# A change to a kernel

A Trainium2 kernel in Tile. Each change is traced through the code before it is run; then its result is given, and at the end why.

## The inputs

From the reference program:

~~~python
D_MODEL = 1024
BATCH = 1
SEQ = 512
DEPTH = 2
CHUNK = 64
Q_BLOCK = 128
PLE_DIM = 256
D_FF = 2816
EPS = 1e-6
SSD_HEADS = 16
SSD_HEAD_DIM = 64
D_SSM = SSD_HEADS * SSD_HEAD_DIM
SSD_GROUPS = 2
SSD_HEADS_PER_GROUP = SSD_HEADS // SSD_GROUPS
SSD_STATE = 128
CONV_WIDTH = 4
CONV_DIM = D_SSM + 2 * SSD_GROUPS * SSD_STATE
MLA_HEADS = 8
QK_NOPE_DIM = 128
QK_ROPE_DIM = 64
V_HEAD_DIM = 128
Q_LORA_RANK = 384
KV_LORA_RANK = 256
D_MLA = MLA_HEADS * V_HEAD_DIM
D_MIX = D_SSM + D_MLA
ROPE_THETA = 10000.0
IN_WIDTHS = (D_SSM, CONV_DIM, SSD_HEADS, Q_LORA_RANK, KV_LORA_RANK, QK_ROPE_DIM)
D_IN_PROJ = D_SSM + CONV_DIM + SSD_HEADS + Q_LORA_RANK + KV_LORA_RANK + QK_ROPE_DIM
kernel_name = "hybrid_ssd_mla_macaron_ple"
~~~

The reference program's inputs, by name, type and shape:

~~~text
x: float32 [1, 512, 1024]
p: float32 [2, 1, 512, 256]
positions: int32 [1, 512]
ffn1_norm: float32 [2, 1024]
ffn1_w_in: float32 [2, 1024, 5632]
ffn1_w_out: float32 [2, 2816, 1024]
mix_norm: float32 [2, 1024]
w_in_mix: float32 [2, 1024, 3280]
conv_w: float32 [2, 4, 1536]
conv_b: float32 [2, 1536]
dt_bias: float32 [2, 16]
a_log: float32 [2, 16]
d_skip: float32 [2, 16]
ssd_norm: float32 [2, 1024]
q_a_norm: float32 [2, 384]
w_q_b: float32 [2, 384, 1536]
kv_a_norm: float32 [2, 256]
w_kv_b: float32 [2, 256, 2048]
w_out_mix: float32 [2, 2048, 1024]
ffn2_norm: float32 [2, 1024]
ffn2_w_in: float32 [2, 1024, 5632]
ffn2_w_out: float32 [2, 2816, 1024]
ple_norm: float32 [2, 1024]
w_ple_gate: float32 [2, 1024, 1024]
w_ple_proj: float32 [2, 256, 1024]
final_norm: float32 [1024]
~~~

## The kernel

This version passes the check below. Parts that the changes do not touch are left out, as marked.

~~~python
from collections import deque
from contextlib import ExitStack
import concourse.bass as bass
import concourse.tile as tile
from concourse import mybir
from concourse._compat import with_exitstack
from concourse.masks import make_identity
F32 = mybir.dt.float32
F32R = mybir.dt.float32r
BF16 = mybir.dt.bfloat16
I32 = mybir.dt.int32
AF = mybir.ActivationFunctionType
ALU = mybir.AluOpType
AX = mybir.AxisListType
P = 128
T = 512
NC4 = T // P
D = 1024
KD = D // P
FF = 2816
KF = FF // P
EPS = 1e-6
HS = 16
DSSM = 1024
CONV = 1536
QL = 384
KVL = 256
HM = 8
O_XBC = 1024
O_DT = O_XBC + CONV
O_QA = O_DT + HS
O_KV = O_QA + QL
O_KR = O_KV + KVL
SCALE = 192.0 ** -0.5
NEG = -1e30
NSLOT = 76
NRAW = 3
NW = 3
LOOK_DMA = 5
LOOK_SPLIT = 2
TWO_PI = 6.283185307179586
# ... lines 42 to 44 left out
class _Buf:
    __slots__ = ("ap", "tag", "pool")
    def __init__(self, ap, tag, pool):
        self.ap, self.tag, self.pool = ap, tag, pool
    def __getitem__(self, k):
        return self.ap[k]
    @property
    def f(self):
        return self.ap if self.ap.dtype == F32 else self.ap.bitcast(F32)
class _Slots:
    def __init__(self, pool, n, prefix):
        self.pool, self.free, self.n, self.low = pool, deque(f"{prefix}{i}" for i in range(n)), 0, n
    def get(self, dt=F32, shape=(P, T)):
        assert self.free, "no buffer is free"
        tag = self.free.popleft()
        self.low = min(self.low, len(self.free))
        self.n += 1
        return _Buf(self.pool.tile(list(shape), dt, tag=tag, name=f"{tag}_{self.n}"), tag, self)
    def put(self, *bufs):
        for b in bufs:
            self.free.append(b.tag)
@with_exitstack
def kernel_body(ctx: ExitStack, tc: tile.TileContext, a: dict, out: bass.AP):
    nc = tc.nc
    L = a["ffn1_norm"].shape[0]
    const = ctx.enter_context(tc.tile_pool(name="const", bufs=1))
    slots = _Slots(ctx.enter_context(tc.tile_pool(name="slots", bufs=1)), NSLOT, "s")
    banks = _Slots(
        ctx.enter_context(tc.tile_pool(name="banks", bufs=1, space=bass.MemoryType.PSUM)), 8, "b"
    )
    p_raw = ctx.enter_context(tc.tile_pool(name="p_raw", bufs=NRAW))
    p_hi = ctx.enter_context(tc.tile_pool(name="p_hi", bufs=NW))
    p_lo = ctx.enter_context(tc.tile_pool(name="p_lo", bufs=NW))
    small = ctx.enter_context(tc.tile_pool(name="small", bufs=2))
    def S(dt=F32, shape=(P, T)):
        return slots.get(dt, shape)
    def B(shape=(P, T)):
        return banks.get(F32, shape)
    uid = [0]
    def sm(tag, shape, dt=F32, bufs=None):
        uid[0] += 1
        return small.tile(list(shape), dt, tag=tag, name=f"{tag}_{uid[0]}", bufs=bufs)
    mm = nc.tensor.matmul
    tr = nc.tensor.transpose
    V = nc.vector
    A = nc.scalar
    G = nc.gpsimd
    units = []
    def unit(key, nk, cols, *loads):
        units.append((key, nk, cols, loads))
    def kview(w, k0, nk, c0, n):
        return w[k0 * P:(k0 + nk) * P, c0:c0 + n].rearrange("(k p) f -> p k f", p=P)
    def plan_ffn(i, nm, w_in, w_out):
        for f in range(KF):
            unit((i, nm, "g", f), KD, P, (None, kview(w_in, 0, KD, f * P, P)))
            unit((i, nm, "u", f), KD, P, (None, kview(w_in, 0, KD, FF + f * P, P)))
        for m in range(KD):
            for k0 in range(0, KF, 8):
                nk = min(8, KF - k0)
                unit((i, nm, "o", m, k0), nk, P, (None, kview(w_out, k0, nk, m * P, P)))
    def plan_in(i, key, c0):
        unit((i, key), KD, P, (None, kview(a["w_in_mix"][i], 0, KD, c0, P)))
    def plan_z(i, g):
        for k0 in range(0, KD, 2):
            unit((i, "z", g, k0), 2, 512, (None, kview(a["w_in_mix"][i], k0, 2, g * 512, 512)))
    def plan_qk(i, h):
        unit((i, "qn", h), 3, P, (None, kview(a["w_q_b"][i], 0, 3, h * 192, P)))
        unit((i, "kn", h), 2, P, (None, kview(a["w_kv_b"][i], 0, 2, h * 256, P)))
    def plan_rv(i, q):
        wq = a["w_q_b"][i].rearrange("(k p) (h e) -> p k h e", p=P, e=192)
        unit((i, "qr", q), 3, 256,
             *[((k, h), wq[:, k, 4 * q + h, 128:192]) for k in range(3) for h in range(4)])
        wk = a["w_kv_b"][i].rearrange("(k p) (h e) -> p k h e", p=P, e=256)
        unit((i, "v", q), 2, 512,
             *[((k, None), wk[:, k, 4 * q:4 * q + 4, 128:256]) for k in range(2)])
    def plan_so(i, m):
        unit((i, "so", m), 8, P, (None, kview(a["w_out_mix"][i], 0, 8, m * P, P)))
    def plan_mo(i, q, m2):
        unit((i, "mo", q, m2), 4, 256, (None, kview(a["w_out_mix"][i], 8 + 4 * q, 4, m2 * 256, 256)))
    def plan_layer(i):
        plan_ffn(i, "f1", a["ffn1_w_in"][i], a["ffn1_w_out"][i])
        w = a["w_in_mix"][i]
        unit((i, "dr"), KD, 80,
             (slice(0, 16), kview(w, 0, KD, O_DT, HS)), (slice(16, 80), kview(w, 0, KD, O_KR, 64)))
        for j in (8, 9, 10, 11):
            plan_in(i, ("x", j), O_XBC + j * P)
        for j in range(4):
            plan_in(i, ("x", j), O_XBC + j * P)
        plan_z(i, 0)
        for j in range(4, 8):
            plan_in(i, ("x", j), O_XBC + j * P)
        plan_z(i, 1)
        for j in range(3):
            plan_in(i, ("q", j), O_QA + j * P)
        for j in range(2):
            plan_in(i, ("kv", j), O_KV + j * P)
        plan_rv(i, 0)
        plan_qk(i, 0)
        plan_qk(i, 1)
        for m in range(8):
            plan_so(i, m)
            if m == 1:
                plan_qk(i, 2)
            if m == 3:
                plan_qk(i, 3)
        plan_rv(i, 1)
        plan_qk(i, 4)
        plan_qk(i, 5)
        for m2 in range(4):
            plan_mo(i, 0, m2)
            if m2 == 0:
                plan_qk(i, 6)
                plan_qk(i, 7)
        for m2 in range(4):
            plan_mo(i, 1, m2)
        plan_ffn(i, "f2", a["ffn2_w_in"][i], a["ffn2_w_out"][i])
        for m in range(KD):
            unit((i, "pg", m), KD, P, (None, kview(a["w_ple_gate"][i], 0, KD, m * P, P)))
            unit((i, "pp", m), 2, P, (None, kview(a["w_ple_proj"][i], 0, 2, m * P, P)))
    for i in range(L):
        plan_layer(i)
    loaded, split = [], []
    def load_one():
        key, nk, cols, loads = units[len(loaded)]
        raw = p_raw.tile([P, 1024], F32, tag="raw", name=f"raw{len(loaded)}")
        v = raw[:, :nk * cols].rearrange("p (k f) -> p k f", k=nk)
        for where, src in loads:
            if where is None:
                dst = v
            elif isinstance(where, slice):
                dst = v[:, :, where]
            else:
                k, h = where
                if h is None:
                    dst = v[:, k].rearrange("p (h e) -> p h e", h=4)
                else:
                    dst = v[:, k, h * 64:(h + 1) * 64]
            nc.sync.dma_start(out=dst, in_=src)
        loaded.append((raw, nk, cols))
    def split_one():
        j = len(split)
        while len(loaded) <= j:
            load_one()
        raw, nk, cols = loaded[j]
        n = nk * cols
        hi = p_hi.tile([P, 1024], F32R, tag="hi", name=f"hi{j}")
        lo = p_lo.tile([P, 1024], F32R, tag="lo", name=f"lo{j}")
        A.copy(hi[:, :n], raw[:, :n])
        V.tensor_tensor(lo[:, :n], raw[:, :n], hi[:, :n].bitcast(F32), op=ALU.subtract)
        loaded[j] = None
        split.append((hi[:, :n].rearrange("p (k f) -> p k f", k=nk),
                      lo[:, :n].rearrange("p (k f) -> p k f", k=nk)))
    taken = [0]
    def weights(key):
        j = taken[0]
        assert units[j][0] == key, (units[j][0], key)
        taken[0] += 1
        while len(loaded) < min(j + 1 + LOOK_DMA, len(units)):
            load_one()
        while len(split) < min(j + 1 + LOOK_SPLIT, len(units)):
            split_one()
        got, split[j] = split[j], None
        return got
    ident = const.tile([P, P], F32, name="ident")
    make_identity(nc, ident)
    ones = const.tile([P, P], F32, name="ones")
    V.memset(ones, 1.0)
    half = const.tile([P, 16], F32, name="half")
    V.memset(half, -0.5)
    x0 = []
    for q in range(4):
        s0, s1 = S(), S()
        for hf, s in enumerate((s0, s1)):
            nc.sync.dma_start(
                out=s.ap.rearrange("p (c f) -> p c f", c=NC4),
                in_=a["x"][0, :, (2 * q + hf) * P:(2 * q + hf + 1) * P].rearrange("(c p) f -> p c f", p=P))
        x0 += [s0, s1]
    vecs = []
    VR = {"ffn1_norm": 0, "mix_norm": 8, "ffn2_norm": 16, "ple_norm": 24, "conv_b": 32, "conv_w": 44,
          "q_a_norm": 92, "kv_a_norm": 95, "final": 97}
    for i in range(L):
        vr = const.tile([P, P], F32, name=f"vr{i}")
        if i == 0:
            V.memset(vr, 0.0)
        else:
            G.memset(vr, 0.0)
        for nm, n in (("ffn1_norm", 8), ("mix_norm", 8), ("ffn2_norm", 8), ("ple_norm", 8), ("conv_b", 12),
                      ("q_a_norm", 3), ("kv_a_norm", 2)):
            A.dma_start(out=vr[VR[nm]:VR[nm] + n, :], in_=a[nm][i].rearrange("(k p) -> k p", p=P))
        A.dma_start(out=vr[44:92, :], in_=a["conv_w"][i].rearrange("w (j p) -> (w j) p", p=P))
        A.dma_start(out=vr[97:105, :], in_=a["final_norm"].rearrange("(k p) -> k p", p=P))
        vecs.append(vr)
    hb = []
    for i in range(L):
        row = {}
        for nm in ("dt_bias", "a_log", "d_skip"):
            t = const.tile([P, HS], F32, name=f"{nm}{i}")
            A.dma_start(out=t, in_=a[nm][i:i + 1, :].to_broadcast([P, HS]))
            row[nm] = t
        hb.append(row)
    inv = const.tile([P, 32], F32, name="inv")
    A.dma_start(out=inv, in_=a["rope_inv"][0:1, :].to_broadcast([P, 32]))
    pos_i = const.tile([4, P], I32, name="pos_i")
    A.dma_start(out=pos_i, in_=a["positions"].rearrange("b (c p) -> (b c) p", p=P))
    tri = const.tile([P, P], F32, name="tri")
    stri = const.tile([P, P], F32, name="stri")
    G.affine_select(out=tri, in_=ones, compare_op=ALU.is_ge, fill=0.0, base=0, pattern=[[1, P]],
                    channel_multiplier=-1)
    G.affine_select(out=stri, in_=ones, compare_op=ALU.is_gt, fill=0.0, base=0, pattern=[[-1, P]],
                    channel_multiplier=1)
    stri_r = const.tile([P, P], F32R, name="stri_r")
    V.tensor_copy(stri_r, stri)
    mk_l = const.tile([P, P], BF16, name="mk_l")
    mk_r = const.tile([P, P], BF16, name="mk_r")
    G.memset(mk_l, 0.0)
    G.memset(mk_r, 0.0)
    G.memset(mk_l[0:1, 0:64], 1.0)
    G.memset(mk_r[0:1, 64:128], NEG)
    vec = []
    for i in range(L):
        t = const.tile([P, P], F32, name=f"vec{i}")
        vec.append(t)
    def make_vec(i):
        b = B()
        tr(b[:, :P], vecs[i], ident)
        A.copy(vec[i], b[:, :P])
        banks.put(b)
    def vcol(i, nm, k):
        c = VR[nm] + k
        return vec[i][:, c:c + 1]
    def acc_wx(b, w, X, k0=0, first=True, last=True, cs=slice(None)):
        hi, lo = w
        nk = hi.shape[1]
        for kk in range(nk):
            xh, xl = X[k0 + kk]
            st, en = first and kk == 0, last and kk == nk - 1
            mm(b, lhsT=hi[:, kk, cs], rhs=xh, start=st, stop=False)
            mm(b, lhsT=hi[:, kk, cs], rhs=xl, start=False, stop=False)
            mm(b, lhsT=lo[:, kk, cs], rhs=xh, start=False, stop=en)
    def acc_xw(b, w, kk, xp, c, first, last):
        hi, lo = w
        xh, xl = xp
        cs = slice(c * P, (c + 1) * P)
        mm(b, lhsT=xh[:, cs], rhs=hi[:, kk], start=first, stop=False)
        mm(b, lhsT=xl[:, cs], rhs=hi[:, kk], start=False, stop=False)
        mm(b, lhsT=xh[:, cs], rhs=lo[:, kk], start=False, stop=last)
    def halves(src, hi, lo):
        A.copy(hi, src)
        V.tensor_tensor(lo, src, hi.bitcast(F32), op=ALU.subtract)
    class Norm:
        def __init__(self, n, gain=None, dim=D):
            self.n, self.gain, self.dim, self.k, self.X, self.acc = n, gain, dim, 0, [], None
        def add(self, src, operand=True):
            k = self.k
            self.k += 1
            if operand:
                hi, lo = S(F32R), S(F32R)
                w = self.gain(k)
                A.activation(hi.ap, src, AF.Copy, scale=w)
                V.scalar_tensor_tensor(out=lo.ap, in0=src, scalar=w, in1=hi.f, op0=ALU.mult, op1=ALU.subtract)
                self.X.append((hi, lo))
            else:
                y = S()
                A.activation(y.ap, src, AF.Copy, scale=self.gain(k))
                self.X.append(y)
            if self.acc is None:
                self.acc = S()
                A.activation(self.acc.ap, src, AF.Square)
            else:
                sq = S()
                A.activation(sq.ap, src, AF.Square)
                V.tensor_tensor(self.acc.ap, self.acc.ap, sq.ap, op=ALU.add)
                slots.put(sq)
        @property
        def ops(self):
            return [(h.ap, l.ap) for h, l in self.X]
        def stats(self, prior=None):
            b = B()
            bv = b.ap.rearrange("p (c e) -> p c e", c=8)
            for c in range(NC4):
                mm(bv[:, c, :], lhsT=self.acc[:, c * P:(c + 1) * P], rhs=ones[:, :64], start=True, stop=True)
            slots.put(self.acc)
            v = sm("nv", [P, NC4], bufs=4)
            if prior is None:
                V.tensor_scalar(v, bv[:, 0:NC4, 0], 1.0 / self.dim, EPS, op0=ALU.mult, op1=ALU.add)
            else:
                r2 = sm("nr2", [P, NC4], bufs=4)
                V.tensor_tensor(r2, prior, prior, op=ALU.mult)
                V.tensor_tensor(v, bv[:, 0:NC4, 0], r2, op=ALU.mult)
                V.tensor_scalar(v, v, 1.0 / self.dim, EPS, op0=ALU.mult, op1=ALU.add)
            banks.put(b)
            r = sm("nr", [P, NC4], bufs=6)
            G.tensor_tensor(r, v, half[:, :NC4], op=ALU.pow)
            if prior is not None:
                r3 = sm("nr", [P, NC4], bufs=6)
                V.tensor_tensor(r3, r, prior, op=ALU.mult)
                r = r3
            self.r = r
        def spread(self):
            b = B()
            for c in range(NC4):
                tr(b[:, c * P:(c + 1) * P], self.r[:, c:c + 1].to_broadcast([P, P]), ident)
            self.rb = S()
            A.copy(self.rb.ap, b.ap)
            banks.put(b)
        def drop(self):
            for h, l in self.X:
                slots.put(h, l)
            if self.rb is not None:
                slots.put(self.rb)
        rb = None
    def gain(i, nm):
        return lambda k: vcol(i, nm, k)
    h = []
    def ffn(i, nm, norm, nxt):
        hid = []
        def evac(bg, bu):
            g, u = S(), S()
            V.tensor_tensor(g.ap, bg.ap, norm.rb.ap, op=ALU.mult)
            banks.put(bg)
            A.activation(g.ap, g.ap, AF.Silu)
            V.tensor_tensor(u.ap, bu.ap, norm.rb.ap, op=ALU.mult)
            banks.put(bu)
            V.tensor_tensor(g.ap, g.ap, u.ap, op=ALU.mult)
            slots.put(u)
            hi, lo = S(F32R), S(F32R)
            halves(g.ap, hi.ap, lo.ap)
            slots.put(g)
            hid.append((hi, lo))
        X = norm.ops
        held = []
        for f in range(KF):
            bg, bu = B(), B()
            acc_wx(bg.ap, weights((i, nm, "g", f)), X)
            if f == 1:
                norm.spread()
            acc_wx(bu.ap, weights((i, nm, "u", f)), X)
            if f == 0:
                norm.stats()
            held.append((bg, bu))
            if f >= 1:
                for pair in held:
                    evac(*pair)
                held = []
        norm.drop()
        H = [(p.ap, q.ap) for p, q in hid]
        for m in range(KD):
            b = B()
            for k0 in range(0, KF, 8):
                acc_wx(b.ap, weights((i, nm, "o", m, k0)), H, k0, k0 == 0, k0 + 8 >= KF)
            V.scalar_tensor_tensor(out=h[m].ap, in0=b.ap, scalar=0.5, in1=h[m].ap, op0=ALU.mult, op1=ALU.add)
            banks.put(b)
            nxt.add(h[m].ap)
        for p, q in hid:
            slots.put(p, q)
    cos2 = const.tile([P, NC4, 2, 32], F32, name="cos2")
    sin2 = const.tile([P, NC4, 2, 32], F32, name="sin2")
    def rope_tables():
        pf = sm("pf", [4, P], bufs=1)
        V.tensor_copy(pf, pos_i)
        b = B()
        tr(b[:, 0:4], pf, ident[0:4, 0:4])
        post = sm("post", [P, 4], bufs=1)
        V.tensor_copy(post, b[:, 0:4])
        banks.put(b)
        s = S()
        ang, n, r, w = (s[:, k * 128:(k + 1) * 128] for k in range(4))
        for c in range(NC4):
            V.tensor_scalar(ang[:, c * 32:(c + 1) * 32], inv, post[:, c:c + 1], None, op0=ALU.mult)
        big = 12582912.0
        V.tensor_scalar(n, ang, 1.0 / TWO_PI, big, op0=ALU.mult, op1=ALU.add)
        V.tensor_scalar(n, n, big, None, op0=ALU.subtract)
        V.scalar_tensor_tensor(out=r, in0=n, scalar=-C1, in1=ang, op0=ALU.mult, op1=ALU.add)
        V.scalar_tensor_tensor(out=r, in0=n, scalar=-C2, in1=r, op0=ALU.mult, op1=ALU.add)
        V.scalar_tensor_tensor(out=r, in0=n, scalar=-C3, in1=r, op0=ALU.mult, op1=ALU.add)
        V.tensor_scalar(r, r, 3.1415925, -3.1415925, op0=ALU.min, op1=ALU.max)
        rv = r.rearrange("p (c e) -> p c e", c=NC4)
        A.activation(sin2[:, :, 0, :], rv, AF.Sin)
        A.activation(w, r, AF.Sin, scale=0.5)
        V.tensor_scalar(sin2[:, :, 1, :], sin2[:, :, 0, :], -1.0, None, op0=ALU.mult)
        V.tensor_tensor(w, w, w, op=ALU.mult)
        wv = w.rearrange("p (c e) -> p c e", c=NC4)
        V.tensor_scalar(cos2[:, :, 0, :], wv, -2.0, 1.0, op0=ALU.mult, op1=ALU.add)
        V.tensor_copy(cos2[:, :, 1, :], cos2[:, :, 0, :])
        slots.put(s)
    def rotate(src, cosv, sinv, n):
        t1, t2 = S(), S()
        v1 = t1[:, :n * 64].rearrange("p (n e) -> p n e", n=n)
        v2 = t2[:, :n * 64].rearrange("p (n e) -> p n e", n=n)
        V.tensor_tensor(v1, src, cosv, op=ALU.mult)
        V.tensor_tensor(v2, src, sinv, op=ALU.mult)
        G.tensor_tensor(v1[:, :, 0:32], v1[:, :, 0:32], v2[:, :, 32:64], op=ALU.add)
        G.tensor_tensor(v1[:, :, 32:64], v1[:, :, 32:64], v2[:, :, 0:32], op=ALU.add)
        slots.put(t2)
        return t1, v1
    def merge(dense, sparse, every):
        due = every
        for dt in dense:
            due -= dt
            while sparse is not None and due <= 0:
                due += every
                if next(sparse, None) is None:
                    sparse = None
        if sparse is not None:
            for _ in sparse:
                pass
    def mixer(i, norm, nxt):
        X = norm.ops
# ... lines 453 to 456 left out
        def in_group(key):
            b = B()
            acc_wx(b.ap, weights((i, key)), X)
            return b
# ... lines 461 to 466 left out
        def conv_a(j, b):
            x, y = S(), S()
            V.tensor_tensor(x.ap, b.ap, norm.rb.ap, op=ALU.mult)
            banks.put(b)
            wc = lambda t: vcol(i, "conv_w", t * 12 + j)
            A.activation(y.ap, x.ap, AF.Identity, bias=vcol(i, "conv_b", j), scale=wc(3))
            for s in (1, 2, 3):
                V.scalar_tensor_tensor(out=y[:, s:], in0=x[:, :T - s], scalar=wc(3 - s), in1=y[:, s:],
                                       op0=ALU.mult, op1=ALU.add)
            slots.put(x)
            A.activation(y.ap, y.ap, AF.Silu)
            return y
# ... lines 479 to 491 left out
        def over_c(t):
            return t[:, None, :].to_broadcast([P, NC4, HS])
        s16 = [P, NC4, HS]
        z0 = sm("d_z", s16)
        V.tensor_tensor(z0, dv[:, :, 0:16], over_c(hrow["dt_bias"]), op=ALU.add)
        mx = sm("d_m", s16)
        V.tensor_scalar(mx, z0, 0.0, None, op0=ALU.max)
        V.scalar_tensor_tensor(out=z0, in0=z0, scalar=0.0, in1=mx, op0=ALU.min, op1=ALU.subtract)
        e = sm("d_e", s16)
        A.activation(e, z0, AF.Exp)
        eA = sm("d_a", [P, HS])
        A.activation(eA, hrow["a_log"], AF.Exp)
        u = sm("d_u", s16)
        V.tensor_scalar(u, e, 1.0, None, op0=ALU.add)
        ln = sm("d_l", s16)
        A.activation(ln, u, AF.Ln)
        V.scalar_tensor_tensor(out=e, in0=u, scalar=1.0, in1=e, op0=ALU.subtract, op1=ALU.subtract)
        V.reciprocal(u, u)
        V.tensor_tensor(e, e, u, op=ALU.mult)
        V.tensor_tensor(ln, ln, e, op=ALU.subtract)
        dt = sm("d_dt", s16)
        V.tensor_tensor(dt, ln, mx, op=ALU.add)
        dA = sm("d_dA", s16)
        V.tensor_scalar(eA, eA, -1.0, None, op0=ALU.mult)
        V.tensor_tensor(dA, dt, over_c(eA), op=ALU.mult)
        dAh, dAl = sm("d_dAh", s16, F32R), sm("d_dAl", s16, F32R)
        halves(dA, dAh, dAl)
# ... lines 519 to 523 left out
        b = B()
        for k, tm in enumerate((tri, stri, ones)):
            mm(b[:, k * 64:(k + 1) * 64], lhsT=tm, rhs=dA.rearrange("p c e -> p (c e)"), start=True, stop=True)
        b10 = in_group(("x", 10))
        dec = sm("d_dec", [P, 3, NC4, HS])
        A.activation(dec.rearrange("p k c e -> p (k c e)"), b[:, 0:192], AF.Exp)
        banks.put(b)
        ea, dte, cd = dec[:, 0], dec[:, 1], dec[:, 2]
        Ct[0] = conv_a(10, b10)
        b11 = in_group(("x", 11))
        Ct[1] = conv_a(11, b11)
        def c_rows(t):
            return t.rearrange("p c j e -> p c (j e)")
        kt, kv_ = rotate(dv[:, :, 16:80], c_rows(cos2), c_rows(sin2), NC4)
        slots.put(drt)
        kd = [S(F32R), S(F32R)]
        kdv = [t.ap.rearrange("p (c j e) -> p c j e", c=NC4, j=2) for t in kd]
        for j in range(2):
            A.copy(kdv[0][:, :, j], kv_)
            V.tensor_tensor(kdv[1][:, :, j], kv_, kdv[0][:, :, j].bitcast(F32), op=ALU.subtract)
        slots.put(kt)
        def key_rows():
            st["kr"] = []
            for t in kd:
                b = B()
                for c in range(NC4):
                    tr(b[:, c * P:(c + 1) * P], t.f[:, c * P:(c + 1) * P], ident)
                r = S(F32R)
                A.copy(r.ap, b.ap)
                banks.put(b)
                slots.put(t)
                st["kr"].append(r)
        def x_tile(j):
            b = in_group(("x", j))
            return conv_a(j, b)
        zs = [[None] * NC4, [None] * NC4]
        def z_dense(g):
            bz = [B() for _ in range(NC4)]
            for k0 in range(0, KD, 2):
                w = weights((i, "z", g, k0))
                for kk in range(2):
                    for c in range(NC4):
                        acc_xw(bz[c].ap, w, kk, X[k0 + kk], c, k0 + kk == 0, k0 + kk == KD - 1)
                    yield 2.6
            for c in range(NC4):
                zs[g][c] = S()
                A.activation(zs[g][c].ap, bz[c].ap, AF.Silu, scale=norm.r[:, c:c + 1])
                banks.put(bz[c])
        def hv(t):
            return t.rearrange("p (e d) -> p e d", d=64)
        def hb8(t, c, g):
            return t[:, c, g * 8:(g + 1) * 8, None].to_broadcast([P, 8, 64])
        yT = []
        def ssd(g, xc):
            b = B()
            for c in range(NC4):
                tr(b[:, c * P:(c + 1) * P], Bt[g][:, c * P:(c + 1) * P], ident)
            Bk = S()
            A.copy(Bk.ap, b.ap)
            banks.put(b)
            yield 1
            b = B()
            for c in range(NC4):
                cs = slice(c * P, (c + 1) * P)
                mm(b[:, cs], lhsT=Bt[g][:, cs], rhs=Ct[g][:, cs], start=True, stop=True)
            cb = S()
            cbv = cb.ap.rearrange("p (c e) -> p c e", c=NC4)
            V.tensor_tensor(cbv, b.ap.rearrange("p (c e) -> p c e", c=NC4),
                            tri[:, None, :].to_broadcast([P, NC4, P]), op=ALU.mult)
            banks.put(b)
            slots.put(Bt[g])
            yield 1
            xdt, xsd, xde = [], [], []
            for c in range(NC4):
                b = B()
                for j in range(4):
                    tr(b[:, j * P:(j + 1) * P], xc[j][:, c * P:(c + 1) * P], ident)
                t, d = S(), S()
                V.tensor_tensor(hv(t.ap), hv(b.ap), hb8(dt, c, g), op=ALU.mult)
                V.tensor_tensor(hv(d.ap), hv(b.ap),
                                hrow["d_skip"][:, g * 8:(g + 1) * 8, None].to_broadcast([P, 8, 64]), op=ALU.mult)
# ... lines 605 to 613 left out
            def seg_rows(c, q):
                sh, sl = S(F32R), S(F32R)
                hs = slice(g * 8 + q * 4, g * 8 + q * 4 + 4)
                tb = tri[:, None, :].to_broadcast([P, 4, P])
                for eng, s, d in ((V, sh, dAh), (G, sl, dAl)):
                    eng.tensor_tensor(s.ap.rearrange("p (e l) -> p e l", e=4), tb,
                                      d.bitcast(F32)[:, c, hs, None].to_broadcast([P, 4, P]), op=ALU.mult)
                return sh, sl
            def seg(c, rows):
                sh, sl = rows
                b = B()
                mm(b.ap, lhsT=stri_r, rhs=sh.ap, start=True, stop=False)
                mm(b.ap, lhsT=stri_r, rhs=sl.ap, start=False, stop=True)
                slots.put(sh, sl)
                M = S()
                A.activation(M.ap, b.ap, AF.Exp)
                banks.put(b)
                mv = M.ap.rearrange("p (e l) -> p e l", e=4)
                V.tensor_tensor(mv, mv, cbv[:, c, None, :].to_broadcast([P, 4, P]), op=ALU.mult)
                return M
# ... lines 634 to 659 left out
            def scaled(c, r):
                t = xsd[c]
                V.scalar_tensor_tensor(out=t.ap, in0=t.ap, scalar=r, in1=wn[g].ap, op0=ALU.mult, op1=ALU.mult)
            late = None
            for n, (c, q) in enumerate(todo):
# ... lines 665 to 690 left out
                for hh in range(8):
                    M = Ms[c, hh // 4]
# ... lines 693 to 713 left out
        for _ in z_dense(0):
# ... lines 715 to 717 left out
        def dense_b():
            for j in range(4, 8):
                b = B()
                w = weights((i, ("x", j)))
                for k in range(KD):
                    acc_wx(b.ap, (w[0][:, k:k + 1], w[1][:, k:k + 1]), X, k, k == 0, k == KD - 1)
                    if k % 2:
                        yield 1.3
                xc1.append(conv_a(j, b))
            yield from z_dense(1)
# ... lines 728 to 730 left out
        def dense_c():
            for nm, nn, cnt in (("q", qn, 3), ("kv", kn, 2)):
                for j in range(cnt):
                    b = B()
                    w = weights((i, (nm, j)))
                    for k in range(KD):
                        acc_wx(b.ap, (w[0][:, k:k + 1], w[1][:, k:k + 1]), X, k, k == 0, k == KD - 1)
                        if k % 2:
                            yield 1.3
                    nn.add(b.ap)
                    banks.put(b)
                if nm == "kv":
                    qn.stats(norm.r)
            sq = sm("sq", [P, NC4])
            V.tensor_scalar(sq, qn.r, SCALE, None, op0=ALU.mult)
# ... lines 746 to 748 left out
        merge(dense_c(), ssd(1, xc1), 1.0)
        kn.stats(norm.r)
        norm.drop()
        Q, Kv = qn.ops, kn.ops
        qh, kh, qrow, vv = {}, {}, {}, {}
        def dense_rv(q):
            w = weights((i, "qr", q))
            q2 = []
            for c in range(NC4):
                b = B()
                for k in range(3):
                    acc_xw(b[:, :256], w, k, Q[k], c, k == 0, k == 2)
                rc = cos2[:, c].rearrange("p j e -> p (j e)")[:, None, :].to_broadcast([P, 4, 64])
                rs = sin2[:, c].rearrange("p j e -> p (j e)")[:, None, :].to_broadcast([P, 4, 64])
                t, tv = rotate(b[:, :256].rearrange("p (n e) -> p n e", n=4), rc, rs, 4)
                banks.put(b)
                s = S(F32R)
                sv = s.ap.rearrange("p (n j e) -> p n j e", n=4, j=2)
                A.copy(sv[:, :, 0], tv)
                V.tensor_tensor(sv[:, :, 1], tv, sv[:, :, 0].bitcast(F32), op=ALU.subtract)
                slots.put(t)
                q2.append(s)
                yield 1.0
            if kn.rb is None:
                kn.spread()
            w = weights((i, "v", q))
            for c in range(NC4):
                b = B()
                for k in range(2):
                    acc_xw(b.ap, w, k, Kv[k], c, k == 0, k == 1)
                hi, lo = S(F32R), S(F32R)
                r = kn.r[:, c:c + 1]
                A.activation(hi.ap, b.ap, AF.Copy, scale=r)
                V.scalar_tensor_tensor(out=lo.ap, in0=b.ap, scalar=r, in1=hi.f, op0=ALU.mult, op1=ALU.subtract)
                banks.put(b)
                vv[q, c] = (hi, lo)
                yield 1.3
            for n in range(4):
                b = B()
                for c in range(NC4):
                    tr(b[:, c * P:(c + 1) * P], q2[c].f[:, n * P:(n + 1) * P], ident)
                s = S(F32R)
                A.copy(s.ap, b.ap)
                banks.put(b)
                qrow[4 * q + n] = s
            slots.put(*q2)
            yield 0.9
        def dense_qk(hd):
            b = B()
            acc_wx(b.ap, weights((i, "qn", hd)), Q)
            hi, lo = S(F32R), S(F32R)
            halves(b.ap, hi.ap, lo.ap)
            banks.put(b)
            qh[hd] = (hi, lo)
            yield 1.9
            b = B()
            acc_wx(b.ap, weights((i, "kn", hd)), Kv)
            t = S()
            V.tensor_tensor(t.ap, b.ap, kn.rb.ap, op=ALU.mult)
            banks.put(b)
            hi, lo = S(F32R), S(F32R)
# ... lines 810 to 813 left out
        def scores(hd, qb):
# ... lines 815 to 818 left out
            kr = st["kr"]
            mm(b[:, :n], lhsT=ql[0][:, qs], rhs=kl[0][:, :n], start=True, stop=False)
            mm(b[:, :n], lhsT=ql[0][:, qs], rhs=kl[1][:, :n], start=False, stop=False)
            mm(b[:, :n], lhsT=ql[1][:, qs], rhs=kl[0][:, :n], start=False, stop=False)
            mm(b[:, :n], lhsT=qrow[hd][:, qs], rhs=kr[0][:, :n], start=False, stop=False)
            mm(b[:, :n], lhsT=qrow[hd][:, qs], rhs=kr[1][:, :n], start=False, stop=False)
            mm(b[:, n - P:n], lhsT=mk_l, rhs=mk_r, start=False, stop=True)
            m = sm("a_m", [P, 1], bufs=4)
            V.tensor_reduce(out=m, in_=b[:, :n], axis=AX.X, op=ALU.max)
# ... lines 828 to 835 left out
            V.tensor_scalar(pr[:, :n], pr[:, :n], ri, None, op0=ALU.mult)
            return pr
        place = {0: (0, 0), 1: (1, 0), 2: (2, 0), 3: (1, 384)}
        order = {0: (0,), 1: (0, 1), 2: (0, 2, 1), 3: (0, 2, 1, 3)}
# ... lines 840 to 879 left out
            def behind():
                hd, qb, pr = pend.popleft()
                if qb == 0:
                    pts[hd] = [[S(F32R) for _ in range(3)] for _ in range(2)]
                flip(hd, qb, pr, pts[hd])
                if qb == NC4 - 1:
                    done.append(hd)
            def value():
                hd = done.popleft()
                values(hd, pts.pop(hd))
# ... lines 890 to 906 left out
        def add_h(m, b):
            V.tensor_tensor(h[m].ap, b.ap, h[m].ap, op=ALU.add)
            banks.put(b)
        def dense_so():
            Y = [(p.ap, q.ap) for p, q in yT]
# ... lines 912 to 925 left out
        def dense_mo(q, last):
            O = [tuple(t.ap for t in mo[4 * q + n]) for n in range(4)]
# ... lines 928 to 941 left out
        def run(gen):
            for _ in gen:
                pass
# ... lines 945 to 951 left out
        merge(dense_mo(0, False), attend(range(4, 8)), 1.3)
        qn.drop()
        kn.drop()
        slots.put(*st["kr"])
        run(dense_mo(1, True))
    def ple_load(i):
        ps = [S(), S()]
        for k in range(2):
            nc.sync.dma_start(out=ps[k].ap.rearrange("p (c f) -> p c f", c=NC4),
                              in_=a["p"][i, 0, :, k * P:(k + 1) * P].rearrange("(c p) f -> p c f", p=P))
        return ps
    def ple(i, norm, nxt, ps, last):
        pT = []
        for k in range(2):
            b = B()
            for c in range(NC4):
                tr(b[:, c * P:(c + 1) * P], ps[k][:, c * P:(c + 1) * P], ident)
            hi, lo = S(F32R), S(F32R)
            halves(b.ap, hi.ap, lo.ap)
            banks.put(b)
            slots.put(ps[k])
            pT.append((hi, lo))
        X = norm.ops
        Y = [(p.ap, q.ap) for p, q in pT]
        def evac(m, bg, bp):
            g = S()
            V.tensor_tensor(g.ap, bg.ap, norm.rb.ap, op=ALU.mult)
            banks.put(bg)
            A.activation(g.ap, g.ap, AF.Sigmoid)
            V.tensor_tensor(g.ap, bp.ap, g.ap, op=ALU.mult)
            banks.put(bp)
            V.tensor_tensor(h[m].ap, h[m].ap, g.ap, op=ALU.add)
            slots.put(g)
            nxt.add(h[m].ap, operand=not last)
        held = []
        for m in range(KD):
            bg, bp = B(), B()
            acc_wx(bg.ap, weights((i, "pg", m)), X)
            if m == 0:
                norm.stats()
            acc_wx(bp.ap, weights((i, "pp", m)), Y)
            held.append((m, bg, bp))
            if m == 1:
                norm.spread()
            if m >= 1:
                for t in held:
                    evac(*t)
                held = []
        norm.drop()
        for p, q in pT:
            slots.put(p, q)
    if True:
        make_vec(0)
        n1 = Norm(KD, gain(0, "ffn1_norm"))
        for m in range(KD):
            b = B()
            for c in range(NC4):
                tr(b[:, c * P:(c + 1) * P], x0[m][:, c * P:(c + 1) * P], ident)
            t = S()
            V.tensor_copy(t.ap, b.ap)
            banks.put(b)
            slots.put(x0[m])
            h.append(t)
            n1.add(t.ap)
        for i in range(1, L):
            make_vec(i)
        rope_tables()
        nxt = n1
        for i in range(L):
            nm = Norm(KD, gain(i, "mix_norm"))
            ffn(i, "f1", nxt, nm)
            n2 = Norm(KD, gain(i, "ffn2_norm"))
            mixer(i, nm, n2)
            n3 = Norm(KD, gain(i, "ple_norm"))
            ps = ple_load(i)
            ffn(i, "f2", n2, n3)
            last = i == L - 1
            nxt = Norm(KD, gain(i, "final") if last else gain(i + 1, "ffn1_norm"))
            ple(i, n3, nxt, ps, last)
        nxt.stats()
        for c in range(NC4):
            for hf in range(2):
                b = B()
                for j in range(4):
                    tr(b[:, j * P:(j + 1) * P], nxt.X[hf * 4 + j][:, c * P:(c + 1) * P], ident)
                o = S()
                if hf:
                    V.tensor_scalar(o.ap, b.ap, nxt.r[:, c:c + 1], None, op0=ALU.mult)
                else:
                    A.activation(o.ap, b.ap, AF.Copy, scale=nxt.r[:, c:c + 1])
                banks.put(b)
                nc.sync.dma_start(out=out[0, c * P:(c + 1) * P, hf * 512:(hf + 1) * 512], in_=o.ap)
                slots.put(o)
    assert taken[0] == len(units)
_INS = ['x', 'p', 'positions', 'ffn1_norm', 'ffn1_w_in', 'ffn1_w_out', 'mix_norm', 'w_in_mix', 'conv_w', 'conv_b',
        'dt_bias', 'a_log', 'd_skip', 'ssd_norm', 'q_a_norm', 'w_q_b', 'kv_a_norm', 'w_kv_b', 'w_out_mix',
        'ffn2_norm', 'ffn2_w_in', 'ffn2_w_out', 'ple_norm', 'w_ple_gate', 'w_ple_proj', 'final_norm']
def kernel(**inputs):
    import numpy as _np
    import concourse.bacc as _bacc
    import concourse.tile as _tile
    from concourse import mybir as _mybir
    from concourse.bass_utils import run_bass_kernel_spmd as _run
    nc = _bacc.Bacc("TRN2", target_bir_lowering=False, num_devices=1)
    arrays, aps = {}, {}
    host = {name: _np.ascontiguousarray(inputs[name]) for name in _INS}
    host["rope_inv"] = (10000.0 ** (-_np.arange(0, 64, 2) / 64.0)).astype(_np.float32)[None, :]
    for name, v in host.items():
        arrays[f"in_{name}_dram"] = v
        aps[name] = nc.dram_tensor(f"in_{name}_dram", v.shape, _mybir.dt.from_np(v.dtype), kind="ExternalInput").ap()
    shape = host["x"].shape
    o = nc.dram_tensor("out_0_dram", shape, _mybir.dt.float32, kind="ExternalOutput").ap()
    with _tile.TileContext(nc) as tc:
        kernel_body(tc, aps, o)
    r = _run(nc, [arrays], core_ids=[0])
    return r.results[0]["out_0_dram"]
~~~

## The check

Each version is built for the chip and then run in the instruction-level simulator with its race detector on. The run must end, and the outputs must be finite and agree with the reference within bounds. A version can fail by a data race, a semaphore race, a deadlock, NaN or inf, wrong values, a read of memory that it has not written, or a refusal by the build. The simulator fills memory that was never written with NaN and refuses most reads of bytes that still belong to an earlier tile. Tile gives a tile its slot at its first write; tiles of one tag take their slots in the order in which the code first writes them, while other ready work may be reordered; a deadlock over slots is found when the kernel is built. The race detector takes semaphore waits and drains, with what follows from them, as order. Queue order serves between TensorE's matmuls and transposes, except in the row-tile case below; on another engine it does not order a compute instruction's write after an earlier compute instruction's read, whatever the distance. It also counts as data races, when nothing orders them, two engines on one PSUM bank and 32-partition quadrant, reads included; two matmuls from different row tiles of one tiling mode into one bank and quadrant; and two Pool instructions in which different Q7 cores both read or both write the same 16 partitions, the cores being counted from each operand's start partition. A wait on an engine's compute instruction covers its earlier compute instructions. Most reads of SBUF or PSUM bytes last written under another tensor's name are refused, padding included.

## Change 1, to the kernel above

~~~diff
--- before.py
+++ after.py
@@ -78,8 +78,8 @@
     small = ctx.enter_context(tc.tile_pool(name="small", bufs=2))
     def S(dt=F32, shape=(P, T)):
         return slots.get(dt, shape)
-    def B(shape=(P, T)):
-        return banks.get(F32, shape)
+    def B(dt=F32):
+        return banks.get(dt)
     uid = [0]
     def sm(tag, shape, dt=F32, bufs=None):
         uid[0] += 1
@@ -164,7 +164,11 @@
     for i in range(L):
         plan_layer(i)
     loaded, split = [], []
+    later = deque()
     def load_one():
+        for _ in range(8):
+            if later:
+                later.popleft()()
         key, nk, cols, loads = units[len(loaded)]
         raw = p_raw.tile([P, 1024], F32, tag="raw", name=f"raw{len(loaded)}")
         v = raw[:, :nk * cols].rearrange("p (k f) -> p k f", k=nk)
@@ -181,6 +185,8 @@
                     dst = v[:, k, h * 64:(h + 1) * 64]
             nc.sync.dma_start(out=dst, in_=src)
         loaded.append((raw, nk, cols))
+    def small_load(out, in_):
+        later.append(lambda: nc.sync.dma_start(out=out, in_=in_))
     def split_one():
         j = len(split)
         while len(loaded) <= j:
@@ -207,45 +213,47 @@
         return got
     ident = const.tile([P, P], F32, name="ident")
     make_identity(nc, ident)
+    ident_r = const.tile([P, P], F32R, name="ident_r")
+    V.tensor_copy(ident_r, ident)
     ones = const.tile([P, P], F32, name="ones")
     V.memset(ones, 1.0)
     half = const.tile([P, 16], F32, name="half")
     V.memset(half, -0.5)
+    gain0 = const.tile([KD, P], F32, name="gain0")
+    nc.sync.dma_start(out=gain0, in_=a["ffn1_norm"][0].rearrange("(k p) -> k p", p=P))
     x0 = []
-    for q in range(4):
-        s0, s1 = S(), S()
-        for hf, s in enumerate((s0, s1)):
-            nc.sync.dma_start(
-                out=s.ap.rearrange("p (c f) -> p c f", c=NC4),
-                in_=a["x"][0, :, (2 * q + hf) * P:(2 * q + hf + 1) * P].rearrange("(c p) f -> p c f", p=P))
-        x0 += [s0, s1]
+    for m in range(KD):
+        t = S()
+        nc.sync.dma_start(out=t.ap.rearrange("p (c f) -> p c f", c=NC4),
+                          in_=a["x"][0, :, m * P:(m + 1) * P].rearrange("(c p) f -> p c f", p=P))
+        x0.append(t)
+        if m == 3:
+            load_one()
+    load_one()
     vecs = []
     VR = {"ffn1_norm": 0, "mix_norm": 8, "ffn2_norm": 16, "ple_norm": 24, "conv_b": 32, "conv_w": 44,
           "q_a_norm": 92, "kv_a_norm": 95, "final": 97}
     for i in range(L):
         vr = const.tile([P, P], F32, name=f"vr{i}")
-        if i == 0:
-            V.memset(vr, 0.0)
-        else:
-            G.memset(vr, 0.0)
+        G.memset(vr, 0.0)
         for nm, n in (("ffn1_norm", 8), ("mix_norm", 8), ("ffn2_norm", 8), ("ple_norm", 8), ("conv_b", 12),
                       ("q_a_norm", 3), ("kv_a_norm", 2)):
-            A.dma_start(out=vr[VR[nm]:VR[nm] + n, :], in_=a[nm][i].rearrange("(k p) -> k p", p=P))
-        A.dma_start(out=vr[44:92, :], in_=a["conv_w"][i].rearrange("w (j p) -> (w j) p", p=P))
-        A.dma_start(out=vr[97:105, :], in_=a["final_norm"].rearrange("(k p) -> k p", p=P))
+            small_load(vr[VR[nm]:VR[nm] + n, :], a[nm][i].rearrange("(k p) -> k p", p=P))
+        small_load(vr[44:92, :], a["conv_w"][i].rearrange("w (j p) -> (w j) p", p=P))
+        small_load(vr[97:105, :], a["final_norm"].rearrange("(k p) -> k p", p=P))
         vecs.append(vr)
     hb = []
     for i in range(L):
         row = {}
         for nm in ("dt_bias", "a_log", "d_skip"):
             t = const.tile([P, HS], F32, name=f"{nm}{i}")
-            A.dma_start(out=t, in_=a[nm][i:i + 1, :].to_broadcast([P, HS]))
+            small_load(t, a[nm][i:i + 1, :].to_broadcast([P, HS]))
             row[nm] = t
         hb.append(row)
     inv = const.tile([P, 32], F32, name="inv")
-    A.dma_start(out=inv, in_=a["rope_inv"][0:1, :].to_broadcast([P, 32]))
+    small_load(inv, a["rope_inv"][0:1, :].to_broadcast([P, 32]))
     pos_i = const.tile([4, P], I32, name="pos_i")
-    A.dma_start(out=pos_i, in_=a["positions"].rearrange("b (c p) -> (b c) p", p=P))
+    small_load(pos_i, a["positions"].rearrange("b (c p) -> (b c) p", p=P))
     tri = const.tile([P, P], F32, name="tri")
     stri = const.tile([P, P], F32, name="stri")
     G.affine_select(out=tri, in_=ones, compare_op=ALU.is_ge, fill=0.0, base=0, pattern=[[1, P]],
@@ -295,6 +303,9 @@
         def __init__(self, n, gain=None, dim=D):
             self.n, self.gain, self.dim, self.k, self.X, self.acc = n, gain, dim, 0, [], None
         def add(self, src, operand=True):
+            self.add_operand(src, operand)
+            self.add_square(src)
+        def add_operand(self, src, operand=True):
             k = self.k
             self.k += 1
             if operand:
@@ -307,6 +318,7 @@
                 y = S()
                 A.activation(y.ap, src, AF.Copy, scale=self.gain(k))
                 self.X.append(y)
+        def add_square(self, src):
             if self.acc is None:
                 self.acc = S()
                 A.activation(self.acc.ap, src, AF.Square)
@@ -347,26 +359,24 @@
             self.rb = S()
             A.copy(self.rb.ap, b.ap)
             banks.put(b)
-        def drop(self):
+        def drop(self, rb=True):
             for h, l in self.X:
                 slots.put(h, l)
-            if self.rb is not None:
+            if rb and self.rb is not None:
                 slots.put(self.rb)
         rb = None
     def gain(i, nm):
         return lambda k: vcol(i, nm, k)
     h = []
-    def ffn(i, nm, norm, nxt):
+    def ffn(i, nm, norm, nxt, start=lambda: None):
         hid = []
         def evac(bg, bu):
-            g, u = S(), S()
+            g = S()
             V.tensor_tensor(g.ap, bg.ap, norm.rb.ap, op=ALU.mult)
             banks.put(bg)
             A.activation(g.ap, g.ap, AF.Silu)
-            V.tensor_tensor(u.ap, bu.ap, norm.rb.ap, op=ALU.mult)
+            V.tensor_tensor(g.ap, bu.ap, g.ap, op=ALU.mult)
             banks.put(bu)
-            V.tensor_tensor(g.ap, g.ap, u.ap, op=ALU.mult)
-            slots.put(u)
             hi, lo = S(F32R), S(F32R)
             halves(g.ap, hi.ap, lo.ap)
             slots.put(g)
@@ -376,25 +386,30 @@
         for f in range(KF):
             bg, bu = B(), B()
             acc_wx(bg.ap, weights((i, nm, "g", f)), X)
-            if f == 1:
+            if f == 0:
+                start()
+                norm.stats()
+            if f == 2:
                 norm.spread()
             acc_wx(bu.ap, weights((i, nm, "u", f)), X)
-            if f == 0:
-                norm.stats()
             held.append((bg, bu))
-            if f >= 1:
+            if f >= 2:
                 for pair in held:
                     evac(*pair)
                 held = []
-        norm.drop()
+        norm.drop(rb=False)
         H = [(p.ap, q.ap) for p, q in hid]
         for m in range(KD):
             b = B()
             for k0 in range(0, KF, 8):
                 acc_wx(b.ap, weights((i, nm, "o", m, k0)), H, k0, k0 == 0, k0 + 8 >= KF)
-            V.scalar_tensor_tensor(out=h[m].ap, in0=b.ap, scalar=0.5, in1=h[m].ap, op0=ALU.mult, op1=ALU.add)
-            banks.put(b)
+            t = S()
+            V.scalar_tensor_tensor(out=t.ap, in0=b.ap, scalar=0.5, in1=norm.rb.ap, op0=ALU.mult, op1=ALU.mult)
+            banks.put(b)
+            V.tensor_tensor(h[m].ap, h[m].ap, t.ap, op=ALU.add)
+            slots.put(t)
             nxt.add(h[m].ap)
+        slots.put(norm.rb)
         for p, q in hid:
             slots.put(p, q)
     cos2 = const.tile([P, NC4, 2, 32], F32, name="cos2")
@@ -545,11 +560,11 @@
         def key_rows():
             st["kr"] = []
             for t in kd:
-                b = B()
+                b = B(F32R)
                 for c in range(NC4):
-                    tr(b[:, c * P:(c + 1) * P], t.f[:, c * P:(c + 1) * P], ident)
+                    tr(b[:, c * P:(c + 1) * P], t[:, c * P:(c + 1) * P], ident_r)
                 r = S(F32R)
-                A.copy(r.ap, b.ap)
+                A.copy(r.ap, b.f)
                 banks.put(b)
                 slots.put(t)
                 st["kr"].append(r)
@@ -784,11 +799,11 @@
                 vv[q, c] = (hi, lo)
                 yield 1.3
             for n in range(4):
-                b = B()
+                b = B(F32R)
                 for c in range(NC4):
-                    tr(b[:, c * P:(c + 1) * P], q2[c].f[:, n * P:(n + 1) * P], ident)
+                    tr(b[:, c * P:(c + 1) * P], q2[c][:, n * P:(n + 1) * P], ident_r)
                 s = S(F32R)
-                A.copy(s.ap, b.ap)
+                A.copy(s.ap, b.f)
                 banks.put(b)
                 qrow[4 * q + n] = s
             slots.put(*q2)
@@ -1001,25 +1016,40 @@
         for p, q in pT:
             slots.put(p, q)
     if True:
-        make_vec(0)
-        n1 = Norm(KD, gain(0, "ffn1_norm"))
+        b = B()
+        tr(b[:, :KD], gain0, ident[0:KD, 0:KD])
+        g0 = const.tile([P, KD], F32, name="g0")
+        V.tensor_copy(g0, b[:, :KD])
+        banks.put(b)
+        n1 = Norm(KD, lambda k: g0[:, k:k + 1])
+        xb = deque()
+        def keep(n):
+            while len(xb) > n:
+                b = xb.popleft()
+                t = S()
+                (A.copy if len(h) % 2 else V.tensor_copy)(t.ap, b.ap)
+                banks.put(b)
+                h.append(t)
         for m in range(KD):
             b = B()
             for c in range(NC4):
                 tr(b[:, c * P:(c + 1) * P], x0[m][:, c * P:(c + 1) * P], ident)
-            t = S()
-            V.tensor_copy(t.ap, b.ap)
-            banks.put(b)
+            n1.add_operand(b.ap)
             slots.put(x0[m])
-            h.append(t)
-            n1.add(t.ap)
-        for i in range(1, L):
-            make_vec(i)
-        rope_tables()
+            xb.append(b)
+        keep(6)
+        def start():
+            assert not later
+            keep(0)
+            for t in h:
+                n1.add_square(t.ap)
+            for i in range(L):
+                make_vec(i)
+            rope_tables()
         nxt = n1
         for i in range(L):
             nm = Norm(KD, gain(i, "mix_norm"))
-            ffn(i, "f1", nxt, nm)
+            ffn(i, "f1", nxt, nm, *([] if i else [start]))
             n2 = Norm(KD, gain(i, "ffn2_norm"))
             mixer(i, nm, n2)
             n3 = Norm(KD, gain(i, "ple_norm"))
~~~

### Trace

1. The hunks, in order.
- `B(dt=F32)` replaces the shape argument; it reaches the eight PSUM tags.
- `later`, `small_load` and the pops in `load_one` move the constant loads from the Scalar queue to the sync queue, up to eight per weight load.
- `ident_r` [128,128] F32R, `gain0` [8,128] and later `g0` [128,8] are new const tiles. The x loads are rewritten with two early `load_one` calls, and both `vr` memsets are on Pool.
- `Norm.add` is split in two; `drop` gains `rb`.
- `ffn` gains `start`, drops `u`, holds three bank pairs, and applies `norm.rb` at the output.
- `key_rows` and `dense_rv` transpose F32R directly.
- The opening takes gains from `g0`, holds x banks in `xb`, and delays squares, vectors and rope tables to `start`.

2. Does every deferred load get issued? Each layer queues 7 + 2 rows for `vr` and 3 for `hb`: 12, so 24 for two layers, plus `inv` and `pos_i`: 26. The two early `load_one` calls precede any append, so they pop nothing. `weights((0,"f1","g",0))` has j=0 and loads to length 6, so four more calls run: 8, 8, 8 and 2. `assert not later` in `start` therefore holds, since `start()` follows that call. The closure binds `out` and `in_` as arguments, so a loop's later `t` or `vr` cannot change the target.

3. Can the sync queue lock against the slots? `raw` has three buffers. Raw0 and raw1 are early, raw2 follows the first eight small loads, and raw3 waits until split 0 has read raw0. In the traced order small loads 17 to 24 sit behind raw3, and 25 and 26 behind raw3 and raw4. Do splits 0 to 2 need any of those? `split_one` reads only raw and hi. Scalar and Vector work before it is the opening: `n1.add_operand` and `keep(6)`, which read x banks and `g0`. `g0` comes from `gain0`, the first load on sync, and x0 is also ahead. The consumers of the small loads, `make_vec`, `rope_tables` and the mixer, are traced after the first three splits. Thus raw3 to raw5 drain and the small loads follow. No cycle forms here.

4. Are the late constants written before their reads? `G.memset(vr, 0.0)` is traced before the queued row loads, and those before `make_vec` in `start`. Rows not loaded keep zero. `inv` and `pos_i` precede `rope_tables`; the `hb` tiles precede the mixer. `vcol` is first called by `nm.add` in the first FFN's output loop, after `vec[0]` exists. `n1` uses `g0`, so no gain reads an unwritten `vec`. Tile's tracked dependencies supply the waits between Pool, DMA and TensorE.

5. Banks in the opening. The `gain0` transpose takes one and returns it after the copy to `g0`. The loop over m=0..7 then takes all eight with no put; `keep(6)` stands after the loop and returns two. FFN f=0 takes `bg, bu`: those two, leaving none. Then `start` runs `keep(0)` and returns six before `make_vec`, `rope_tables` or `stats` ask for one. Does `bg`'s first matmul wait for something later? It waits for the copy of `xb[0]`, traced earlier in `keep(6)`. The pool never asserts empty, and the order is sound.

6. Contents of `h`. `keep` pops left, so h is m=0..7 in order, copied by Vector for even m and Scalar for odd m. `add_operand` reads the same bank from Scalar and Vector; Tile serialises accesses to one bank by two engines, so the Trainium skill's PSUM page warning on collisions, reads included, is met. Each Vector instruction has one PSUM tensor input. `add_square` runs over all eight h before `norm.stats()`, so `acc` is complete.

7. FFN banks at f=0,1,2: held pairs give 2, 4 and 6. At f=0 `stats` makes 3; at f=2 `spread` makes 7 of 8. All three pairs are then evacuated after `rb` is written. From f=3 to f=21 one pair at a time is held. `spread` needs `r` from f=0, which is there.

8. Is the FFN arithmetic the same? Hidden was silu(g·r)·(u·r); it is now silu(g·r)·u. `rb` varies only along the free axis, tokens, and is equal on all partitions. The output matmul contracts partitions, so r factors out per token: 0.5·b·rb + h. The new `scalar_tensor_tensor` computes exactly (b·0.5)·rb, then `t` is added to h. The product stays fp32 with split halves, so relative precision is unchanged. `drop(rb=False)` keeps `rb` until `slots.put(norm.rb)` after the loop; there is no double put.

9. Slot count, worst visible FFN: second one, with `ps`. h 8, hid 44, rb 1, next X 16, acc 1, sq 1, ps 2: 73 of 76. `t` is put before `nxt.add`, so it does not add to that peak. In the gate phase: 8 + 16 + 1 + 42 + 3 + 2 = 72. The count fits.

10. F32R transposes. Input, identity and output are all F32R, so the PSUM page's rule that a transpose writes the input dtype uncast is satisfied; the element is four bytes, so the two-byte pairing does not arise. Producers: `kd` and `q2` are filled through F32R views by Scalar and Vector, over 4·2·64 = 512 columns, and `ident_r` by Vector `tensor_copy`. Values in F32R are already rounded, and the transpose writes them uncast. Evacuation reads `b.f`, a bitcast of the same tile, not another name. Whether the builder takes F32R in transpose mode is not stated by the Trainium skill; ordinary F32R matmuls stand throughout the printed kernel, and nothing printed forbids it. This remains open.

11. Row tiles: the `gain0` transpose contracts 8 partitions, starting at 0, into its own bank. That bank is reused at m=7 only after the copy to `g0`. The later full-array write is separated by that wait.

12. Space. Slots 155648, weight pools 9·4096 = 36864, visible const 8256, visible small about 7456 with 32-byte padding: 208224. Growth is 512 + 512 + 32 = 1056, giving 209280 against about 212,800, about 3,500 spare. Small tiles in left-out lines cannot be added; those lines already fit before, and the growth is small.

13. Left-out callers of `B` might pass a shape; every printed call is `B()`, and nothing is guessed of the others.

14. Forecast: no fault was found. The riskiest new access is the F32R transpose, supported by matching dtypes in `tr(..., ident_r)` and F32R producers; next is the deferred load, closed by four pops covering 26 entries. Residual doubt lies in the builder's transpose rule and the unseen space.

Verdict before the run: it passes the check (chance of passing: 82 in 100).

### Result

The version passed the check.

## Why change 1 passed

A near version read memory that it had not written, or went out of bounds:

~~~text
RuntimeError: Attempt to read data for sbuf tensor pos_i_120 (id: 30) accessed memory that's uninitialized
~~~

From that version to this one:

~~~diff
--- before.py
+++ after.py
@@ -167,5 +167,5 @@
     later = deque()
     def load_one():
-        for _ in range(3):
+        for _ in range(8):
             if later:
                 later.popleft()()
@@ -1023,4 +1023,12 @@
         banks.put(b)
         n1 = Norm(KD, lambda k: g0[:, k:k + 1])
+        xb = deque()
+        def keep(n):
+            while len(xb) > n:
+                b = xb.popleft()
+                t = S()
+                (A.copy if len(h) % 2 else V.tensor_copy)(t.ap, b.ap)
+                banks.put(b)
+                h.append(t)
         for m in range(KD):
             b = B()
@@ -1028,10 +1036,10 @@
                 tr(b[:, c * P:(c + 1) * P], x0[m][:, c * P:(c + 1) * P], ident)
             n1.add_operand(b.ap)
-            t = S()
-            (A.copy if m % 2 else V.tensor_copy)(t.ap, b.ap)
-            banks.put(b)
             slots.put(x0[m])
-            h.append(t)
+            xb.append(b)
+        keep(6)
         def start():
+            assert not later
+            keep(0)
             for t in h:
                 n1.add_square(t.ap)
~~~

The riskiest point is a deferred load traced after its reader: Tile's dependencies follow the traced accesses, so a read traced first waits for no later write. Here 26 small loads are queued: 18 `vr` rows, then six head vectors, `inv`, and `pos_i` last. The two early `load_one()` calls run before anything is queued. `weights((i, nm, "g", f))` at j=0 raises `loaded` from 2 to 6, so four calls pop 8, 8, 8 and 2. `start()` follows that call, and `assert not later` confirms the queue is empty before `rope_tables()` runs `V.tensor_copy(pf, pos_i)`.

The near version had `for _ in range(3):` and no assert. By the same count, four calls issue 12 of 26 loads, leaving `pos_i` and `inv` unissued. Its message names `pos_i_120` as uninitialized, which fits that first read in `rope_tables`. Six of the nine row loads of `vr1` would also be late; they would read as the zeros of `G.memset(vr, 0.0)`, so no message would name them (not run alone). The rule comes from the code's order and the message: the write must be traced before the read.

The trace in hindsight. The forecast was right. Step 2 decided it: 26 entries, and four calls popping 8, 8, 8 and 2 before `start()`. Step 4 added that `inv` and `pos_i` precede `rope_tables`. Two slips in wording. Step 13 says every printed call is `B()`, but the diff adds two `B(F32R)` calls, which pass a dtype and not a shape. Step 14 says "four pops covering 26 entries"; there are 26 pops, made in four calls. The bank counts, the 73 and 72 slots and the 209280-byte sum recount correctly. The pass settles for this build the doubts left open in steps 10, 12 and 13: the F32R transposes, the unseen space and the unseen callers of `B`. Nothing is settled about the chip.

To carry over. When loads are put on a queue of closures drained a few at a time, count the entries, the calls traced before the first reader and the pops per call; a buffer cleared by memset can hide a late load that an unfilled one reports.
